# A change to a kernel

A Trainium2 kernel in raw Bass. Each change is traced through the code before it is run; then its result is given, and at the end why.

## The inputs

From the reference program:

~~~python
D_MODEL = 1024
BATCH = 1
SEQ = 512
DEPTH = 2
CTX_LEN = 256
GRID_W = 64
D_MIX = D_MODEL
W_ATTN = D_MIX // 4
W_FOURIER = D_MIX // 4
W_CONV = D_MIX // 4
W_POOL = D_MIX // 4
HEAD_DIM = 64
N_Q_HEADS = W_ATTN // HEAD_DIM
N_KV_HEADS = 2
Q_PER_KV = N_Q_HEADS // N_KV_HEADS
N_FOURIER_HEADS = 4
FOURIER_HEAD_DIM = W_FOURIER // N_FOURIER_HEADS
CONV_WIDTH = 31
POOL_WINDOWS = (2, 4, 8, 16)
POOL_GROUP = W_POOL // len(POOL_WINDOWS)
D_FF = -(-(8 * D_MODEL) // (3 * 256)) * 256
ROPE_THETA = 10000.0
Q_BLOCK = 128
EPS = 1e-6
ATTN_SCALE = HEAD_DIM ** -0.5
OFF_Q = 0
OFF_K = OFF_Q + N_Q_HEADS * HEAD_DIM
OFF_V = OFF_K + N_KV_HEADS * HEAD_DIM
OFF_F = OFF_V + N_KV_HEADS * HEAD_DIM
OFF_C = OFF_F + W_FOURIER
OFF_P = OFF_C + 2 * W_CONV
D_IN = OFF_P + W_POOL
RET_HEADS = 8
RET_DK = 64
RET_DV = 128
RET_CHUNK = 128
CONV_W = 1024
CONV_K = 3
MLA_HEADS = 8
MLA_NOPE = 128
MLA_ROPE = 64
MLA_DV = 128
Q_LORA = 384
KV_LORA = 256
ATTN_BLOCK = 128
ROPE_BASE = 10000.0
def setup_inputs(seed=0):
    out = dict(first_inputs(seed))
    for name, value in second_inputs(seed + 1).items():
        if name != "x":
            out[name + "_2"] = value
    return out
def setup_inputs(seed=0):
    import zlib
    import numpy as np
    out = dict(_drawn_inputs(seed))
    spreads = {}
    factors = {'g_norm1': 3.294,
     'q_norm_g': 8.0,
     'k_norm_g': 8.0,
     'conv_dw_b': 4.54,
     'conv_ln_g': 6.771,
     'conv_ln_b': 6.039,
     'pool_scale': 5.072,
     'post_norm_2': 3.716,
     'even_conv_b_2': 30.727,
     'ret_gn_2': 6.412,
     'q_a_norm_2': 8.0,
     'kv_a_norm_2': 4.925}
    for name, (base, spread) in spreads.items():
        noise = np.random.default_rng([zlib.crc32(name.encode()), seed]).standard_normal(out[name].shape)
        drawn = base * np.exp(spread * noise) if base else spread * noise
        out[name] = __import__('jax').numpy.asarray(drawn.astype(out[name].dtype))
    for name, factor in factors.items():
        out[name] = (out[name] * factor).astype(out[name].dtype)
    return out
~~~

## The kernel

This version passes the check below. Parts that the changes do not touch are left out, as marked.

~~~python
from contextlib import ExitStack
import numpy as np
import concourse.bass as bass
from concourse import mybir
F32 = mybir.dt.float32
F32R = mybir.dt.float32r
I32 = mybir.dt.int32
ALU = mybir.AluOpType
ACT = mybir.ActivationFunctionType
AX = mybir.AxisListType
P = 128
NX, NC = 512, 256
NT = NX + NC
DC = 8
FH = 11
EPS = 1e-6
RAW = 4
SBUF_END = 229312
# ... lines 19 to 26 left out
class Gemm:
    def __init__(self, name, kc, n, j0, at):
        self.name, self.kc, self.n, self.j0, self.at = name, kc, n, j0, at
def plan():
    gemms, used = [], {}
    j = 0
    for name, kc, n in (
        [x for l in range(2) for x in (
            (f"win{l}", 8, 13), (f"wout{l}", 8, 8),
# ... lines 36 to 42 stand in the diff
        j += n
    return gemms
GEMMS = plan()
GEMM = {g.name: g for g in GEMMS}
MOD_FIRST = 16
MOD_ALL = 40
MOD_STARTS = (0, MOD_FIRST, 40, 62, 70, 92)
JMOD = GEMM["wout0"].j0 + 2
# ... lines 51 to 57 left out
def _par_layout():
    at = 0
# ... lines 60 to 73 left out
def _con_layout():
    at = 0
# ... lines 76 to 81 left out
def wait(eng, sem, value):
    if isinstance(value, int) and value <= 0:
        return
    eng.wait_ge(sem, value)
def build_program(nc, d):
    stack = ExitStack()
    with stack:
        base = nc.sbuf_base
        top = [(base + 63) // 64 * 64]
        def at(name, shape, dt, offset):
            return nc.alloc_sbuf_tensor_at(name, [P, shape], dt, offset=offset)
# ... lines 93 to 97 left out
        X = Xf[:, :].rearrange("p (c t) -> p c t", c=DC)
        xhi_t, xlo_t = sb("operand_hi", DC * NT, F32R), sb("operand_lo", DC * NT, F32R)
        XH = xhi_t[:, :].rearrange("p (c t) -> p c t", c=DC)
        XL = xlo_t[:, :].rearrange("p (c t) -> p c t", c=DC)
# ... lines 102 to 106 left out
        cosT, sinT = sb("cosT", NX), sb("sinT", NX)
# ... lines 108 to 111 left out
        region = top[0]
        silu_c = at("silu_c", 2 * DC * P, F32, SBUF_END - 8 * DC * P)
        mod_half = [cosT, sinT]
        def pa(name):
            a, w = PAR[name]
            return par[:, a:a + w]
        def co(name):
            a, w = CON[name]
            return con[:, a:a + w]
# ... lines 121 to 136 left out
        wf = smallw[:, 0:512].rearrange("p (k m) -> p k m", k=2)
        wpw = smallw[:, 512:1024].rearrange("p (k m) -> p k m", k=2)
        wpl = smallw[:, 1024:1280].rearrange("p (k m) -> p k m", k=2)
        zone = top[0] = max(top[0], region + 24 * NX * 4)
        W = [sb(f"work{s}", NT) for s in range(8)]
# ... lines 142 to 148 stand in the diff
        HL = hlo_t[:, :].rearrange("p (c t) -> p c t", c=FH)
        fsilu, fh = sb("ffn_silu", NT), sb("ffn_h", NT)
        endB = top[0]
        phase()
        QK = sb("ret_qk", 8 * NX)[:, :].rearrange("p (c t) -> p c t", c=8)
        VE = sb("ret_v", 4 * 1024)[:, :].rearrange("p (b f) -> p b f", b=4)
        RT = sb("ret_r", 8 * NX)[:, :].rearrange("p (c t) -> p c t", c=8)
        MH = at("mix_hi", 8 * NX, F32R, region)[:, :].rearrange("p (c t) -> p c t", c=8)
        ML = at("mix_lo", 8 * NX, F32R, region + 8 * NX * 4)[:, :].rearrange("p (c t) -> p c t", c=8)
        Y = at("layer_y", 8 * NX, F32, region + 16 * NX * 4)[:, :].rearrange("p (c t) -> p c t", c=8)
        assert zone >= top[0]
        decay = [at(f"decay{s}", NX, F32, zone + s * NX * 4) for s in range(2)]
        scT = [at(f"scoresT{s}", 1280, F32, zone + (2 * NX + 1280 * s) * 4) for s in range(2)]
        ce_c, ce_u, ce_y, ce_s, ce_z = (at(n, NX + 2, F32, zone + i * 2112) for i, n in enumerate(("ce_c", "ce_u", "ce_y", "ce_s", "ce_z")))
# ... lines 163 to 166 left out
        VO = sb("v_lat", 4 * 1024)[:, :].rearrange("p (b f) -> p b f", b=4)
        SG = sb("silu_gate", 8 * NX)[:, :].rearrange("p (c t) -> p c t", c=8)
        QR = X[:, :, NX:NT]
        kr = sb("k_rope", NX)
# ... lines 171 to 182 stand in the diff
        M0, M1, MM = ps("misc0", 1024), ps("misc1", 512), ps("misc2", 512)
        def sem(name):
            return stack.enter_context(nc.semaphore(name))
        raw_landed = [sem(f"raw_landed{s}") for s in range(RAW)]
        hi_ready, lo_ready = sem("hi_ready"), sem("lo_ready")
        panel_done = sem("panel_done")
        bank_free = [sem("bank_free0"), sem("bank_free1")]
        mod_step, afac_ready, c_ready, c_landed = sem("mod_step"), sem("afac_ready"), sem("c_ready"), sem("c_landed")
        half_landed = [sem("half_landed0"), sem("half_landed1")]
        par_landed, x_landed, small_landed = sem("par_landed"), sem("x_landed"), sem("small_landed")
        rope_landed, out_landed = sem("rope_landed"), sem("out_landed")
        sq_ready, sq_used, sd_ready, rs_ready = sem("sq_ready"), sem("sq_used"), sem("sd_ready"), sem("rs_ready")
        square_ready, square_added = sem("square_ready"), sem("square_added")
        t_ready = sem("t_ready")
        operand_hi, operand_lo = sem("operand_hi"), sem("operand_lo")
# ... lines 198 to 204 stand in the diff
        probs_ready, probsT_ready, probsT_copied, pv_done = (
            sem("probs_ready"), sem("probsT_ready"), sem("probsT_copied"), sem("pv_done"))
        gated = sem("gated")
        ln_sum, ln_centered, ln_scaled, ln_act, pool_ready = (
            sem("ln_sum"), sem("ln_centered"), sem("ln_scaled"), sem("ln_act"), sem("pool_ready"))
        h_hi, h_lo = sem("h_hi"), sem("h_lo")
        decay_landed, ret_scores, ret_masked, ret_pv, ret_copied, ret_normed = (
            [sem("decay_landed0"), sem("decay_landed1")], sem("ret_scores"), sem("ret_masked"), sem("ret_pv"), sem("ret_copied"), sem("ret_normed"))
        ce_tick, trig = sem("ce_tick"), sem("trig")
        def where(g, i, u):
            jj = g.j0 + u
# ... lines 216 to 227 left out
        def freed(eng, j):
            wait(eng, bank_free[j % 2], j // 2 + 1)
# ... lines 230 to 253 left out
        def _(sp):
# ... lines 255 to 257 left out
            def mod_panel(k):
# ... lines 259 to 263 left out
                sp.dma_start(raw[r % RAW][:, 0:DC * P], d["wmod"][k]).then_inc(raw_landed[r % RAW], 16)
            def panels(name, first=0, stop=None):
                g = GEMM[name]
                def body(i, u):
# ... lines 268 to 277 left out
                    sp.dma_start(raw[slot][:, 0:g.kc * P], d[f"w{g.kc}"][g.at + 4 * i + u]).then_inc(raw_landed[slot], 16)
# ... lines 279 to 281 left out
            sp.dma_start(X[:, :, :], d["xt"]).then_inc(x_landed, 16)
# ... lines 283 to 293 left out
            for c in range(DC):
                sp.wait_ge(resid_ready, DC + c + 1)
                sp.dma_start(d["out"][:, c, :], X[:, c, 0:NX]).then_inc(out_landed, 16)
            sp.wait_ge(out_landed, 16 * DC)
# ... lines 298 to 308 left out
        def _(pe):
            n = dict(sq=0, inst=0, op=0, rope=0, unit=0, turn=0, added=0, direct=0, spread=0)
            xh, xl = (lambda k: XH[:, k, :]), (lambda k: XL[:, k, :])
            def big(name, xh, xl, width, ready=0, after=None, ready_sem=operand_lo):
                g = GEMM[name]
                def body(i, u):
                    j, b, used, _, _ = where(g, i, u)
                    p = 4 * i + u
                    pe.wait_ge(lo_ready, j + 1)
                    wait(pe, bank_free[b], used)
                    first = isinstance(p, int) and p == 0
                    tw = width(p) if callable(width) else width
                    segs = [s for s in SEGS if s[0] < tw]
                    for k in range(g.kc):
                        if first:
                            wait(pe, ready_sem, ready - g.kc + k + 1)
                        for q, (w, a) in enumerate(((whi, xh(k)), (whi, xl(k)), (wlo, xh(k)))):
                            for t0, tn in segs:
                                mm = pe.matmul(G[b][:, t0:t0 + tn], w[b][:, k * P:(k + 1) * P], a[:, t0:t0 + tn],
                                               start=(k == 0 and q == 0), stop=(k == g.kc - 1 and q == 2))
                    mm.then_inc(panel_done, 1)
                    if after is not None:
                        after(p)
                each_panel(pe, g, body)
            def sum_squares(nchunks, width, sq_tiles, by_head=False, total=None):
                h, nb = (2, width // P) if by_head else (1, width // P)
                sel = co("half") if by_head else ones[:, 0:1]
                wait(pe, sd_ready, n["inst"])
                if total is not None:
                    n["added"] += DC - 1
                    pe.wait_ge(square_added, n["added"])
                for c in range(nchunks):
                    if total is None:
                        n["direct"] += 1
                        pe.wait_ge(sq_ready, n["direct"])
                    square = sq_tiles[n["sq"] % 2] if total is None else total
                    for tb in range(nb):
                        mm = pe.matmul(MM[:, h * tb:h * tb + h], square[:, tb * P:(tb + 1) * P], sel,
                                       start=(c == 0 and tb == 0), stop=(c == nchunks - 1 and tb == nb - 1),
                                       skip_group_check=True)
                    mm.then_inc(sq_used, 1)
                    n["sq"] += 1
                n["inst"] += 1
            def spread_roots(width, sq_tiles, free=None):
                pe.wait_ge(rs_ready, n["spread"] + 1)
                if free is not None:
                    free()
                r = sq_tiles[2 + n["spread"] % 2]
                for tb in range(width // P):
                    mm = pe.transpose(M0[:, tb * P:(tb + 1) * P], r[:, tb * P:(tb + 1) * P], ident)
                mm.then_inc(rb_ready, 1)
                n["spread"] += 1
            def rms(nchunks, width, sq_tiles, by_head=False, free=None, total=None):
                sum_squares(nchunks, width, sq_tiles, by_head, total)
                spread_roots(width, sq_tiles, free)
# ... lines 364 to 378 left out
            def rotate(chunk, perm):
                wait(pe, rope_done, n["rope"])
                o = M1[:, 0:NX] if len(chunk.shape) == 2 else M1[:, 0:NX].rearrange("p (a t) -> p a t", a=2)
                pe.matmul(o, perm, chunk, start=True, stop=True).then_inc(rot_ready, 1)
                n["rope"] += 1
# ... lines 384 to 420 left out
            for l in range(2):
# ... lines 422 to 427 left out
                def qk_norm(p, l=l):
                    if 2 <= p - 3 <= 5:
                        sum_squares(1, win_width(l, p - 1), W, True)
                    if 2 <= p - 4 <= 5:
                        spread_roots(win_width(l, p - 2), W, lambda: wait(pe, qk_normed, 4 * l + p - 6))
# ... lines 433 to 444 left out
                nb = width // P
                fb = 6 * l
                for tb in range(nb):
                    wait(pe, ft_copied, fb + tb - 1)
                    for c in range(2):
                        mm = pe.matmul(M0[:, 512 * (tb % 2) + 256 * c:512 * (tb % 2) + 256 * c + 256],
                                       PR[:, c, tb * P:(tb + 1) * P], dftd, start=True, stop=True)
                    mm.then_inc(ft_ready, 1)
                freed(pe, g.j0 + g.n - 1)
# ... lines 454 to 466 stand in the diff
                for m in range(2):
                    small_product(l, lambda k, m: wf[:, k, m * P:(m + 1) * P], lambda k, s: PR[:, k, segs[s][0]:segs[s][0] + segs[s][1]],
                                  segs, 2, m)
                wait(pe, operand_lo, n["op"])
                pe.wait_ge(rope_done, n["rope"])
# ... lines 472 to 499 left out
                for half in range(2):
                    big(f"fin{l}{half}", xh, xl, width, ready=n["op"])
                    big(f"fout{l}{half}", lambda k: HH[:, k, :], lambda k: HL[:, k, :], width,
                        ready=FH * (2 * l + half + 1), ready_sem=h_lo)
# ... lines 504 to 506 left out
            def turn_value(name, j):
                freed(pe, j)
                turn((vfD if name == "ov" else vfE)[j % 2], NX // P, lambda: wait(pe, turn_copied, n["turn"] - 1))
# ... lines 510 to 516 left out
            pe.wait_ge(rope_done, n["rope"])
# ... lines 518 to 536 left out
            def head_norm(p):
                if 1 <= p <= 7:
                    spread_roots(NX, W, lambda: wait(pe, ret_normed, p))
                if p <= 6:
                    sum_squares(1, NX, W)
            sum_squares(1, NX, W)
            spread_roots(NX, W)
            sum_squares(1, NX, W)
            big("eg", xh, xl, NX, ready=n["op"], after=lambda p: head_norm(p + 1))
            n["op"] += 8
            big("eout0", lambda k: MH[:, k, :], lambda k: ML[:, k, :], NX, ready=n["op"])
            big("econv", xh, xl, NX, ready=n["op"])
            n["op"] += 8
            big("eout1", lambda k: MH[:, k, :], lambda k: ML[:, k, :], NX, ready=n["op"])
            rms(1, NX, W, total=W[1])
# ... lines 552 to 568 stand in the diff
            pe.wait_ge(rope_done, n["rope"])
            def score2(unit, o):
                h, q0, _, nk = unit
                part = slice(64 * (h % 2), 64 * (h % 2) + 64)
                yield pe.matmul(o[:, 0:nk], QN[:, h, q0:q0 + P], KN[:, h, 0:nk], start=True, stop=False)
                piece = QR[part, 2 * (h // 2) + q0 // 256, q0 % 256:q0 % 256 + P]
                yield pe.matmul(o[:, 0:nk], piece, kr[part, 0:nk], start=False, stop=True)
            attention(units2, score2, lambda h, kb: VO[:, kb, h * P:(h + 1) * P],
                      lambda h, q0: (M1, MM)[h % 2][:, q0:q0 + P], (dprobs, dprobsT), 2)
            big("oout", xh, xl, NX, ready=n["op"])
            rms(1, NX, WY, total=WY[1])
        @block.scalar
        def _(act):
            n = dict(sq=0, squared=0, added=0, inst=0, op=0, mp=0, t=0, unit=0, turn=0)
            eps = co("eps")
            def high(j_static, rnd):
# ... lines 585 to 588 left out
                nc.scalar.activation(whi[j_static % 2][:, 0:w], raw[j_static % RAW][:, 0:w], ACT.Copy).then_inc(hi_ready, 1)
            def stage(name, evac=None, after=None):
                g = GEMM[name]
                def body(i, u):
                    j, b, _, _, _ = where(g, i, u)
                    act.wait_ge(panel_done, j + 1)
                    if evac is not None:
                        evac(i, u, G[b], bank_free[b])
                    js = g.j0 + u + (4 * i if isinstance(i, int) else 4)
                    high(js + 2, (g.j0 + u + 2) // RAW + i + ring_shift(js + 2))
                    if after is not None:
                        after(i, u)
                each_panel(act, g, body)
            def rms(sources, width, Wt, ready):
                for c, src in enumerate(sources):
                    ready(c)
                    wait(act, sq_used, n["sq"] - 1)
                    nc.scalar.activation(Wt[n["sq"] % 2][:, 0:width], src, ACT.Square).then_inc(sq_ready, 1)
                    n["sq"] += 1
            def square(c, src, width, tile, total, ready):
# ... lines 609 to 611 left out
                nc.scalar.activation((total if c == 0 else tile)[:, 0:width], src, ACT.Square).then_inc(square_ready, 1)
                n["added"] += c > 0
                n["sq"] += c == DC - 1
            def root(width, dim, heads=1):
                act.wait_ge(sq_used, n["sq"])
                wait(act, rs_ready, n["inst"] - 1)
                k, a = heads * width // P, 12 * (n["inst"] % 2)
                nc.scalar.activation(rootT[:, a:a + k], MM[:, 0:k], ACT.Sqrt, bias=eps,
                                     scale=1.0 / dim).then_inc(sd_ready, 1)
                n["inst"] += 1
            def high_operand(dst, src, scale=None):
                if scale is None:
                    nc.scalar.activation(dst, src, ACT.Copy).then_inc(operand_hi, 1)
                else:
                    nc.scalar.activation(dst, src, ACT.Copy, scale=scale).then_inc(operand_hi, 1)
                n["op"] += 1
            def norm_mod(l, which, width):
                root(width, 1024)
                if l == 0 and which == 0:
                    high(0, ring_shift(0))
                    high(1, ring_shift(0))
                for c in range(DC):
                    act.wait_ge(t_ready, n["t"] + 1)
                    n["t"] += 1
                    for s, (t0, tn) in enumerate([s for s in SEGS if s[0] < width]):
                        m = 2 * ((24 if which else 0) + c) + s
                        ins = nc.scalar.activation(XH[:, c, t0:t0 + tn], W[4 + c % 4][:, t0:t0 + tn], ACT.Identity,
# ... lines 639 to 650 stand in the diff
                high_operand(dst[:, 0:width], src[:, 0:width], scale)
            def attention(units, scale, tiles, finish):
                ends = head_ends(units)
                base = n["unit"]
                def exps(i):
# ... lines 656 to 661 left out
                def copies(i):
# ... lines 663 to 665 left out
                    nc.scalar.activation(tiles[1][i % 2][:, 0:nk], M0[:, 0:nk], ACT.Copy).then_inc(probsT_copied, 1)
# ... lines 667 to 680 left out
            nc.scalar.activation(silu_c[:, :], silu_c[:, :], ACT.Silu).then_inc(c_ready, 1)
            act.wait_ge(par_landed, 32)
            act.wait_ge(x_landed, 16)
            for l in range(2):
# ... lines 685 to 689 left out
                act.dma_start(cosT[:, :], d["cosx"]).then_inc(rope_landed, 16)
                act.dma_start(sinT[:, :], d["sinx"]).then_inc(rope_landed, 16)
                act.dma_start(smallw[:, :], d["small"][l]).then_inc(small_landed, 16)
                def win_out(i, u, src, free, l=l, segs=segs):
# ... lines 694 to 708 left out
                    ins.then_inc(free, 1)
                def qk_norm(i, u, l=l):
                    p = 4 * i + u
                    if 5 <= p <= 8:
                        root(win_width(l, p - 1), 64, 2)
                    if 4 <= p <= 7:
                        tw = win_width(l, p)
                        rms([PR[:, p - 2, 0:tw]], tw, W, lambda _: freed(act, GEMM[f"win{l}"].j0 + p))
                    if p == 11:
                        n["turn"] += 1
                        act.wait_ge(turned, n["turn"])
                        nc.scalar.activation(vtok[:, 0:NT], M0[:, 0:NT], ACT.Copy).then_inc(turn_copied, 1)
# ... lines 721 to 738 stand in the diff
                for m in range(2):
                    mix_out(small_out(l, m), XH[:, 2 + m, :], width)
                def finish1(h, q0, qn):
                    part = slice(64 * (h % 2), 64 * (h % 2) + 64)
                    high_operand(XH[part, h // 2, q0:q0 + qn], M1[part, 0:qn])
                attention(units1(l), 0.125, (W[0:2], W[2:4]), finish1)
                act.wait_ge(ln_centered, l + 1)
                rms([acc[:, c, 0:width] for c in range(2)], width, W, lambda c: None)
                root(width, 256)
                for c in range(2):
                    act.wait_ge(ln_scaled, 2 * l + c + 1)
                    nc.scalar.activation(acc[:, c, 0:width], acc[:, c, 0:width], ACT.Silu, scale=pa(f"lng{l}")[:, c:c + 1],
                                         bias=pa(f"lnb{l}")[:, c:c + 1]).then_inc(ln_act, 1)
# ... lines 752 to 759 left out
                for half in range(2):
                    g = GEMM[f"fin{l}{half}"]
                    def silu(i, u, src, free, g=g):
                        if u % 2 == 0:
                            wait(act, bank_free[(g.j0 + u - 1) % 2], (g.j0 + u - 1) // 2 + 2 * i + 1)
                            nc.scalar.activation(fsilu[:, 0:width], src[:, 0:width], ACT.Silu).then_inc(free, 1)
                    def hidden(i, u, g=g):
                        if u % 2:
                            _, b, used, _, _ = where(g, i, u)
                            act.wait_ge(bank_free[b], used + 1)
                            nc.scalar.activation(HH[:, 2 * i + u // 2, 0:width], fh[:, 0:width], ACT.Copy).then_inc(h_hi, 1)
# ... lines 771 to 781 left out
                    stage(g.name, silu, hidden_and_mod)
                    def mod_and_square(i, u, half=half):
                        if l == 0:
                            mod_load(i, u, 22 + 30 * half, 4 if half else 8)
                        if half:
                            chunk_square(4 * i + u, GEMM[f"fout{l}1"], width, fsilu, fh)
# ... lines 788 to 798 stand in the diff
                def out(i, u, src, free):
                    nc.scalar.activation(tiles[(GEMM[name].j0 + u) % 2][:, 0:NX], src[:, 0:NX], ACT.Copy).then_inc(free, 1)
                def by_token(p):
                    act.wait_ge(turned, n["turn"] + 1)
                    nc.scalar.activation(dst[:, :, p * P:(p + 1) * P],
                                         M0[:, 512 * (n["turn"] % 2):512 * (n["turn"] % 2) + 512].rearrange("p (b f) -> p b f", b=4),
                                         ACT.Copy).then_inc(turn_copied, 1)
                    n["turn"] += 1
                stage(name, out, lambda i, u: by_token(4 * i + u - 1) if 4 * i + u else None)
                by_token(7)
            value_stage("ev", vfE, VE)
            for h in range(8):
                act.wait_ge(ret_pv, h + 1)
                nc.scalar.activation(RT[:, h, :], (M1, MM)[h % 2][:, 0:NX], ACT.Copy).then_inc(ret_copied, 1)
# ... lines 813 to 815 left out
            def head_square(h):
                rms([RT[:, h, :]], NX, W, lambda _: act.wait_ge(ret_copied, 8))
# ... lines 818 to 821 left out
            def eg_out(i, u, src, free):
                wait(act, t_ready, n["t"] - 1)
                nc.scalar.activation(W[4 + u % 2][:, 0:NX], src[:, 0:NX], ACT.Silu).then_inc(free, 1)
            def eg_high(i, u):
# ... lines 826 to 830 left out
                act.wait_ge(t_ready, n["t"] + 1)
# ... lines 832 to 836 left out
            def ce_out(i, u, src, free):
                if u == 3:
                    wait(act, t_ready, t0 + i)
                    nc.scalar.activation(ce_s[:, 0:NX], src[:, 0:NX], ACT.Silu).then_inc(free, 1)
            def ce_high(i, u):
                if u == 3:
                    act.wait_ge(t_ready, t0 + i + 1)
                    nc.scalar.activation(MH[:, i, :], ce_z[:, 0:NX], ACT.Copy).then_inc(operand_hi, 1)
            stage("econv", ce_out, ce_high)
            n["t"] += 8
            n["op"] += 8
            stage("eout1", None, lambda i, u: square(4 * i + u, Y[:, 4 * i + u, :], NX, W[0], W[1],
# ... lines 849 to 864 stand in the diff
                    nc.scalar.activation(QN[:, p, :], src[:, 0:NX], ACT.Copy).then_inc(free, 1)
                else:
                    nc.scalar.activation(QR[:, 2 * (p - 8):2 * (p - 8) + 2, :],
                                         src[:, 0:NX].rearrange("p (a t) -> p a t", a=2), ACT.Copy).then_inc(free, 1)
# ... lines 869 to 875 stand in the diff
                gates[0] += 1
                act.wait_ge(gated, gates[0])
                high_operand(XH[:, h, 0:NX], SG[:, h, :])
            attention(units2, 192.0 ** -0.5, (dprobs, dprobsT), finish2)
            stage("oout", None, lambda i, u: square(4 * i + u, Y2[:, 4 * i + u, :], NX, WY[0], WY[1],
                                                    lambda c: freed(act, GEMM["oout"].j0 + c)))
            root(NX, 1024)
        @block.vector
        def _(dve):
            n = dict(inst=0, op=0, t=0, step=0, rope=0, unit=0, squared=0, added=0, spread=0)
# ... lines 886 to 912 left out
            def low_operand(dst, src, hi, scale=None):
                dve.wait_ge(operand_hi, n["op"] + 1)
                if scale is None:
                    ins = nc.vector.tensor_tensor(dst, src, hi.bitcast(F32), ALU.subtract)
                else:
                    ins = nc.vector.scalar_tensor_tensor(dst, src, scale, hi.bitcast(F32), ALU.mult, ALU.subtract)
                ins.then_inc(operand_lo, 1)
                n["op"] += 1
            def norm_mod(l, which, width):
                r = invert(width, W)
                ws = [s for s in SEGS if s[0] < width]
                def low(c):
# ... lines 925 to 932 left out
                for c in range(DC):
                    if c >= 4:
                        dve.wait_ge(operand_lo, n["op"] - 1)
                    for s, (t0, tn) in enumerate(ws):
                        a = 16 * which + 8 * s + c
                        ins = nc.vector.scalar_tensor_tensor(W[4 + c % 4][:, t0:t0 + tn], X[:, c, t0:t0 + tn], afac[:, a:a + 1],
                                                             r[:, t0:t0 + tn], ALU.mult, ALU.mult)
                    ins.then_inc(t_ready, 1)
                    n["t"] += 1
# ... lines 942 to 948 stand in the diff
                    if c < k:
                        wait(dve, operand_lo, n["op"] - (1 if c < 2 else 0))
                        nc.vector.scalar_tensor_tensor(Wt[6 + c % 2][:, 0:NX], sources[c], gain[:, c:c + 1], r,
# ... lines 952 to 958 stand in the diff
                    t = Wt[4 + c % 2][:, 0:NX]
                    link(nc.vector.scalar_tensor_tensor(t, Yt[:, c, :], gain[:, c:c + 1], r, ALU.mult, ALU.mult))
                    nc.vector.tensor_tensor(X[:, c, 0:NX], X[:, c, 0:NX], t, ALU.add).then_inc(resid_ready, 1)
            def rope(chunk, tmp, three=False):
                view = (lambda a: a.rearrange("p (a t) -> p a t", a=2)) if three else (lambda a: a)
                dve.wait_ge(rot_ready, n["rope"] + 1)
                n["rope"] += 1
                link(nc.vector.tensor_tensor(view(tmp), view(M1[:, 0:NX]), view(sinT[:, :]), ALU.mult))
                link(nc.vector.tensor_tensor(chunk, chunk, view(cosT[:, :]), ALU.mult))
                nc.vector.tensor_tensor(chunk, chunk, view(tmp), ALU.add).then_inc(rope_done, 1)
# ... lines 969 to 987 left out
            def ring_mod(k):
                r = mod_ring(k)
                src = raw[r % RAW]
# ... lines 991 to 1059 left out
            for l in range(2):
# ... lines 1061 to 1166 left out
                for half in range(2):
                    g = GEMM[f"fin{l}{half}"]
                    def hidden(i, u, g=g, l=l, half=half):
# ... lines 1170 to 1176 left out
                        dve.wait_ge(bank_free[1 - b], (g.j0 + u - 1) // 2 + 2 * i + 1)
# ... lines 1178 to 1187 left out
                              (lambda p, half=half: half_mod(0, p, 22 + 30 * half, 4 if half else 8)) if l == 0 else None,
                              (width, fsilu, fh) if half else None)
                freed(dve, last(f"fout{l}1"))
                freed(dve, last(f"fout{l}1") - 1)
# ... lines 1192 to 1198 stand in the diff
            tau = (6.28125, 0.0019350051879882812, 3.019915981956753e-07)
            link(nc.vector.tensor_copy(ang, sinT[:, :].bitcast(I32)))
            link(nc.vector.tensor_scalar(ang, ang, co("inv"), None, ALU.mult))
            for s in range(2):
# ... lines 1203 to 1211 left out
                nc.vector.tensor_scalar(r, r, 3.1415925, -3.1415925, ALU.min, ALU.max).then_inc(trig, 1)
            dve.wait_ge(act_step, 2)
# ... lines 1214 to 1216 left out
            for h in range(8):
# ... lines 1218 to 1220 left out
                for jb, c0, cn in RET_AT:
                    src = G[h % 2][:, c0:c0 + cn] if c0 < 1024 else M0[:, 512 * (h % 2):512 * (h % 2) + cn]
# ... lines 1223 to 1230 left out
            for p in range(8):
# ... lines 1232 to 1237 left out
                nc.vector.tensor_tensor(W[6 + p % 2][:, 0:NX], W[4 + p % 2][:, 0:NX], RT[:, p, :], ALU.mult).then_inc(t_ready, 1)
# ... lines 1239 to 1248 left out
            def short_conv(i, u):
# ... lines 1250 to 1252 left out
                if u == 0:
                    dve.wait_ge(t_ready, t0 + i)
                    nc.vector.tensor_copy(ce_c[:, 0:NX], G[b][:, 0:NX]).then_inc(bank_free[b], 1)
                elif u == 1:
                    dve.wait_ge(bank_free[1 - b], (g.j0 + u - 1) // 2 + 2 * i + 1)
# ... lines 1258 to 1269 left out
                else:
                    dve.wait_ge(bank_free[1 - b], (g.j0 + u - 1) // 2 + 2 * i + 1)
                    dve.wait_ge(bank_free[b], used + 1)
                    dve.wait_ge(operand_lo, op0 + i)
                    nc.vector.tensor_tensor(ce_z[:, 0:NX], ce_c[:, 0:NX], ce_s[:, 0:NX], ALU.mult).then_inc(t_ready, 1)
# ... lines 1275 to 1279 left out
            g = GEMM["eout1"]
            freed(dve, last("eout0"))
            freed(dve, last("eout0") - 1)
            for p in range(8):
                j, b = g.j0 + p, (g.j0 + p) % 2
                dve.wait_ge(panel_done, j + 1)
                nc.vector.tensor_tensor(Y[:, p, :], G[b][:, 0:NX], Y[:, p, :], ALU.add).then_inc(bank_free[b], 1)
                add_square(p, NX, W[0], W[1])
            freed(dve, last("eout1"))
# ... lines 1289 to 1301 stand in the diff
                nc.vector.tensor_tensor(SG[:, h, :], o[:, 0:NX], SG[:, h, :], ALU.mult).then_inc(gated, 1)
                low_operand(XL[:, h, 0:NX], SG[:, h, :], XH[:, h, 0:NX])
            attention(units2, 192.0 ** -0.5, (dprobs, dprobsT), finish2, True)
            g = GEMM["oout"]
            for p in range(8):
                j, b = g.j0 + p, (g.j0 + p) % 2
# ... lines 1308 to 1310 left out
            freed(dve, last("oout"))
# ... lines 1312 to 1315 left out
def panel(w, cols):
    w = np.asarray(w)[:, cols]
    return w.reshape(-1, P, P).transpose(1, 0, 2).reshape(P, -1)
def panels(inp):
    by = {}
    def add(name, items):
        g = GEMM[name]
        assert len(items) == g.n, name
        by.setdefault(g.kc, []).extend(items)
    run = lambda a: np.arange(a, a + P)
    for l in range(2):
# ... lines 1327 to 1332 left out
        for half in range(2):
            add(f"fin{l}{half}", [panel(inp["w_ffn_in"][l], run(2 * FH * P * s + (FH * half + i) * P))
                                  for i in range(FH) for s in range(2)])
            add(f"fout{l}{half}", [panel(inp["w_ffn_out"][l][FH * P * half:FH * P * (half + 1)], run(P * m)) for m in range(8)])
    w = inp["even_w_in_2"][0]
    add("eqk", [panel(w, run(P * c)) for c in range(8)])
    add("ev", [panel(w, run(1024 + P * c)) for c in range(8)])
    add("eg", [panel(w, run(2048 + P * c)) for c in range(8)])
    add("eout0", [panel(inp["even_w_out_2"][0][0:1024], run(P * m)) for m in range(8)])
    add("econv", [panel(w, run(at + P * c)) for c in range(8) for at in (4096, 5120, 3072, 6144)])
# ... lines 1343 to 1349 stand in the diff
        + [panel(w, np.concatenate([r0 + 192 * 2 * c, r0 + 192 * (2 * c + 1)])) for c in range(4)])
    w = inp["w_kvb_2"][0]
    add("ok", [panel(w, run(256 * h)) for h in range(8)])
    add("ov", [panel(w, run(256 * h + P)) for h in range(8)])
    add("oout", [panel(inp["odd_w_out_2"][0], run(P * m)) for m in range(8)])
# ... lines 1355 to 1378 left out
def constants():
# ... lines 1380 to 1387 left out
    perm1, perm2 = np.zeros((P, P)), np.zeros((P, P))
# ... lines 1389 to 1429 left out
def kernel(**inputs):
# ... lines 1431 to 1437 left out
    for l in range(2):
        small[l, :, 0:512] = inp["w_fourier"][l].reshape(2, P, 256).transpose(1, 0, 2).reshape(P, 512)
        small[l, :, 512:1024] = inp["w_conv_pw"][l].reshape(2, P, 256).transpose(1, 0, 2).reshape(P, 512)
        for q in range(4):
            part, at = 64 * (q % 2), 1024 + P * (q // 2) + 64 * (q % 2)
# ... lines 1443 to 1461 left out
~~~

## The check

Each version is built for the chip and then run in the instruction-level simulator with its race detector on. The run must end, and the outputs must be finite and agree with the reference within bounds. A version can fail by a data race, a semaphore race, a deadlock, NaN or inf, wrong values, a read of memory that it has not written, or a refusal by the build. The simulator fills memory that was never written with NaN and refuses most reads of bytes that still belong to an earlier tile.

## Change 1, to the kernel above

~~~diff
--- before.py
+++ after.py
@@ -36,7 +36,7 @@
             (f"fin{l}0", 8, 2 * FH), (f"fout{l}0", FH, 8),
             (f"fin{l}1", 8, 2 * FH), (f"fout{l}1", FH, 8))]
         + [("eqk", 8, 8), ("ev", 8, 8), ("eg", 8, 8), ("eout0", 8, 8), ("econv", 8, 32), ("eout1", 8, 8),
-           ("oin", 8, 14), ("oq", 3, 12), ("ok", 2, 8), ("ov", 2, 8), ("oout", 8, 8)]
+           ("oin", 8, 6), ("ogate", 8, 8), ("oq", 3, 12), ("ok", 2, 8), ("ov", 2, 8), ("oout", 8, 8)]
     ):
         gemms.append(Gemm(name, kc, n, j, used.get(kc, 0)))
         used[kc] = used.get(kc, 0) + n
@@ -142,7 +142,7 @@
         endA = top[0]
         pB = at("pool_b", PP_W, F32, zone + 5120 * 4)
         ftok = at("fourier_tok", 6 * 512, F32, zone)
-        dft = [at(f"dft{s}", 1024, F32, zone + (3072 + 1024 * s) * 4) for s in range(2)]
+        dft = [at(f"dft{s}", 1024, F32, zone + (3072 + 1024 * s) * 4) for s in range(3)]
         phase()
         hhi_t, hlo_t = sb("hidden_hi", FH * NT, F32R), sb("hidden_lo", FH * NT, F32R)
         HH = hhi_t[:, :].rearrange("p (c t) -> p c t", c=FH)
@@ -171,12 +171,16 @@
         dprobs = [sb(f"dprobs{s}", NX) for s in range(2)]
         dprobsT = [sb(f"dprobsT{s}", NX) for s in range(2)]
         vfD = dprobs
+        LQH, LQL = (at(f"latent_q_{x}", 3 * NX, F32R, region + 16 * NX * 4 + x_at * 4)[:, :].rearrange("p (c t) -> p c t", c=3)
+                    for x, x_at in (("hi", 0), ("lo", 3 * NX)))
+        LKH, LKL = (at(f"latent_kv_{x}", 2 * NX, F32R, SBUF_END - 8 * DC * P + x_at * 4)[:, :].rearrange("p (c t) -> p c t", c=2)
+                    for x, x_at in (("hi", 0), ("lo", 2 * NX)))
         LAT = at("latent", 5 * NX, F32, region + 8 * NX * 4)[:, :].rearrange("p (c t) -> p c t", c=5)
         WL = [at(f"work_latent{s}", NX, F32, region + s * NX * 4) for s in range(8)]
         WY = [at(f"work_out{s}", NX, F32, region + (8 + s) * NX * 4) for s in range(8)]
         Y2 = at("layer_y2", 8 * NX, F32, region)[:, :].rearrange("p (c t) -> p c t", c=8)
         endD = top[0]
-        assert max(endA, endB) <= SBUF_END - 8 * DC * P and endD <= SBUF_END
+        assert max(endA, endB, endD) <= SBUF_END - 8 * DC * P
         def ps(name, width):
             return stack.enter_context(nc.psum_tensor(name, [P, width], F32))
         G = [ps("prod0", 1024), ps("prod1", 1024)]
@@ -198,7 +202,7 @@
         resid_ready = sem("resid_ready")
         conv_tick, dve_step, act_step = sem("conv_tick"), sem("dve_step"), sem("act_step")
         ft_ready, ft_copied, dft_landed, dft_used, fy_copied = (
-            sem("ft_ready"), sem("ft_copied"), [sem("dft_landed0"), sem("dft_landed1")], sem("dft_used"), sem("fy_copied"))
+            sem("ft_ready"), sem("ft_copied"), [sem("dft_landed0"), sem("dft_landed1"), sem("dft_landed2")], sem("dft_used"), sem("fy_copied"))
         mp_ready, rb_ready, turned, turn_copied = sem("mp_ready"), sem("rb_ready"), sem("turned"), sem("turn_copied")
         qk_normed, rot_ready, rope_done = sem("qk_normed"), sem("rot_ready"), sem("rope_done")
         scores_ready, negmax_ready, exp_done = sem("scores_ready"), sem("negmax_ready"), sem("exp_done")
@@ -454,13 +458,13 @@
                 freed(pe, g.j0 + g.n - 2)
                 for tb in range(nb):
                     pe.wait_ge(ft_copied, fb + tb + 1)
-                    pe.wait_ge(dft_landed[tb % 2], 16 * ((fb + tb) // 2 + 1))
+                    pe.wait_ge(dft_landed[tb % 3], 16 * (2 * l + tb // 3 + 1))
                     t0, tn = SEGS[tb // 4]
                     lastb = tb == 3 or tb == 5
                     for c in range(2):
                         for q in range(2):
                             mm = pe.matmul(G[c][:, t0:t0 + tn], ftok[:, tb * 512 + c * 256 + q * P:tb * 512 + c * 256 + (q + 1) * P],
-                                           dft[tb % 2][:, q * tn:(q + 1) * tn], start=(tb in (0, 4) and q == 0),
+                                           dft[tb % 3][:, q * tn:(q + 1) * tn], start=(tb in (0, 4) and q == 0),
                                            stop=(lastb and q == 1))
                     mm.then_inc(dft_used, 1)
                 pe.wait_ge(fy_copied, 2 * (l + 1))
@@ -552,17 +556,26 @@
             rms(DC, NX, W, free=lambda: pe.wait_ge(resid_ready, DC))
             n["op"] += DC
             big("oin", xh, xl, NX, ready=n["op"])
-            freed(pe, GEMM["oin"].j0 + 5)
-            rms(3, NX, WL)
-            rms(2, NX, WL, free=lambda: pe.wait_ge(t_ready, 8 * DC + 3))
+            def latent_norm(p):
+                if p in (0, 2):
+                    sum_squares(3 - p // 2, NX, WL)
+                elif p == 1:
+                    spread_roots(NX, WL)
+                elif p == 3:
+                    spread_roots(NX, WL, lambda: pe.wait_ge(t_ready, 8 * DC + 3))
+                elif p == 4:
+                    freed(pe, GEMM["oin"].j0 + 5)
+                    rotate(kr[:, 0:NX], co("perm2"))
+            big("ogate", xh, xl, NX, ready=n["op"], after=latent_norm)
             n["op"] += 5
-            rotate(kr[:, 0:NX], co("perm2"))
-            big("oq", xh, xl, NX, ready=n["op"] - 2)
-            for c in range(4):
-                freed(pe, GEMM["oq"].j0 + 8 + c)
-                rotate(QR[:, 2 * c:2 * c + 2, :], co("perm2"))
-            big("ok", lambda k: XH[:, 3 + k, :], lambda k: XL[:, 3 + k, :], NX, ready=n["op"])
-            big("ov", lambda k: XH[:, 3 + k, :], lambda k: XL[:, 3 + k, :], NX, ready=n["op"],
+            big("oq", lambda k: LQH[:, k, :], lambda k: LQL[:, k, :], NX, ready=n["op"] - 2)
+            kvh, kvl = (lambda k: LKH[:, k, :]), (lambda k: LKL[:, k, :])
+            def rotate_query(p):
+                if p % 2 == 0:
+                    freed(pe, GEMM["oq"].j0 + 8 + p // 2)
+                    rotate(QR[:, p:p + 2, :], co("perm2"))
+            big("ok", kvh, kvl, NX, ready=n["op"], after=rotate_query)
+            big("ov", kvh, kvl, NX, ready=n["op"],
                 after=lambda p: turn_value("ov", GEMM["ov"].j0 + p - 1) if p else None)
             turn_value("ov", last("ov"))
             pe.wait_ge(turn_copied, n["turn"])
@@ -639,12 +652,11 @@
                                                    bias=pa(f"mod{l}")[:, m:m + 1])
                     ins.then_inc(operand_hi, 1)
                     n["op"] += 1
-            def norm_plain(sources, dim, Wt, dst):
-                root(NX, dim)
-                for c in range(len(sources)):
+            def normed_high(dst, Wt):
+                for c in range(len(dst)):
                     act.wait_ge(t_ready, n["t"] + 1)
                     n["t"] += 1
-                    high_operand(XH[:, dst + c, 0:NX], Wt[6 + c % 2][:, 0:NX])
+                    high_operand(dst[c], Wt[6 + c % 2][:, 0:NX])
             def mix_out(src, dst, width, scale=None):
                 act.wait_ge(mp_ready, n["mp"] + 1)
                 n["mp"] += 1
@@ -721,18 +733,20 @@
                 stage(f"win{l}", win_out, qk_norm)
                 nb, fb = width // P, 6 * l
                 act.wait_ge(rope_done, 4 * (l + 1))
-                for tb in range(2):
-                    act.dma_start(dft[tb][:, 0:1024], d["dftx"][tb]).then_inc(dft_landed[tb % 2], 16)
+                def table_load(tb):
+                    if tb < 4:
+                        act.dma_start(dft[tb % 3][:, 0:1024], d["dftx"][tb]).then_inc(dft_landed[tb % 3], 16)
+                    else:
+                        act.dma_start(dft[tb % 3][:, 0:512], d["dftc"][tb - 4]).then_inc(dft_landed[tb % 3], 16)
+                for tb in range(3):
+                    table_load(tb)
                 for tb in range(nb):
                     act.wait_ge(ft_ready, fb + tb + 1)
                     nc.scalar.activation(ftok[:, tb * 512:(tb + 1) * 512], M0[:, 512 * (tb % 2):512 * (tb % 2) + 512],
                                          ACT.Copy).then_inc(ft_copied, 1)
-                for tb in range(2, nb):
-                    act.wait_ge(dft_used, fb + tb - 1)
-                    if tb < 4:
-                        act.dma_start(dft[tb % 2][:, 0:1024], d["dftx"][tb]).then_inc(dft_landed[tb % 2], 16)
-                    else:
-                        act.dma_start(dft[tb % 2][:, 0:512], d["dftc"][tb - 4]).then_inc(dft_landed[tb % 2], 16)
+                for tb in range(3, nb):
+                    act.wait_ge(dft_used, fb + tb - 2)
+                    table_load(tb)
                 act.wait_ge(dft_used, fb + nb)
                 for c in range(2):
                     nc.scalar.activation(PR[:, c, 0:width], G[c][:, 0:width], ACT.Copy).then_inc(fy_copied, 1)
@@ -788,11 +802,15 @@
                     stage(f"fout{l}{half}", None, mod_and_square)
             act.wait_ge(rope_done, 8)
             act.dma_start(sinT[:, :].bitcast(I32), d["pos"]).then_inc(rope_landed, 16)
-            norm_plain([X[:, c, 0:NX] for c in range(DC)], 1024, W, 0)
-            act.wait_ge(trig, 2)
-            nc.scalar.activation(sinT[:, :], W[0][:, 0:NX], ACT.Sin).then_inc(act_step, 1)
-            nc.scalar.activation(cosT[:, :], W[1][:, 0:NX], ACT.Sin).then_inc(act_step, 1)
-            stage("eqk", lambda i, u, src, free: nc.scalar.activation(QK[:, 4 * i + u, :], src[:, 0:NX], ACT.Copy).then_inc(free, 1))
+            root(NX, 1024)
+            normed_high([XH[:, c, 0:NX] for c in range(DC)], W)
+            def sines(i, u):
+                if 4 * i + u == 5:
+                    act.wait_ge(trig, 2)
+                    nc.scalar.activation(sinT[:, :], W[0][:, 0:NX], ACT.Sin).then_inc(act_step, 1)
+                    nc.scalar.activation(cosT[:, :], W[1][:, 0:NX], ACT.Sin).then_inc(act_step, 1)
+            stage("eqk", lambda i, u, src, free: nc.scalar.activation(QK[:, 4 * i + u, :], src[:, 0:NX], ACT.Copy).then_inc(free, 1),
+                  sines)
             for h in range(2):
                 act.dma_start(decay[h][:, :], d["decay"][h]).then_inc(decay_landed[h], 16)
             def value_stage(name, tiles, dst):
@@ -849,16 +867,25 @@
                                                      lambda c: freed(act, GEMM["eout1"].j0 + c)))
             root(NX, 1024)
             rms([X[:, c, 0:NX] for c in range(DC)], NX, W, lambda c: act.wait_ge(resid_ready, c + 1))
-            norm_plain([X[:, c, 0:NX] for c in range(DC)], 1024, W, 0)
+            root(NX, 1024)
+            normed_high([XH[:, c, 0:NX] for c in range(DC)], W)
             def oin_out(i, u, src, free):
                 p = 4 * i + u
-                dst = LAT[:, p, :] if p < 5 else kr[:, 0:NX] if p == 5 else SG[:, p - 6, :]
-                nc.scalar.activation(dst, src[:, 0:NX], ACT.Silu if p > 5 else ACT.Copy).then_inc(free, 1)
+                nc.scalar.activation(LAT[:, p, :] if p < 5 else kr[:, 0:NX], src[:, 0:NX], ACT.Copy).then_inc(free, 1)
             stage("oin", oin_out)
             rms([LAT[:, c, :] for c in range(3)], NX, WL, lambda c: None)
-            norm_plain([LAT[:, c, :] for c in range(3)], 384, WL, 0)
-            rms([LAT[:, c, :] for c in range(3, 5)], NX, WL, lambda c: None)
-            norm_plain([LAT[:, c, :] for c in range(3, 5)], 256, WL, 3)
+            def latent_norm(i, u):
+                p = 4 * i + u
+                if p == 0:
+                    root(NX, 384)
+                    rms([LAT[:, c, :] for c in range(3, 5)], NX, WL, lambda c: None)
+                elif p == 2:
+                    root(NX, 256)
+                    normed_high([LQH[:, c, :] for c in range(3)], WL)
+                elif p == 4:
+                    normed_high([LKH[:, c, :] for c in range(2)], WL)
+            stage("ogate", lambda i, u, src, free: nc.scalar.activation(SG[:, 4 * i + u, :], src[:, 0:NX], ACT.Silu).then_inc(free, 1),
+                  latent_norm)
             def oq_out(i, u, src, free):
                 p = 4 * i + u
                 if p < 8:
@@ -869,7 +896,6 @@
             act.wait_ge(operand_lo, n["op"])
             stage("oq", oq_out)
             stage("ok", lambda i, u, src, free: nc.scalar.activation(KN[:, 4 * i + u, :], src[:, 0:NX], ACT.Copy).then_inc(free, 1))
-            act.wait_ge(rope_done, 8 + 8 + 5)
             value_stage("ov", vfD, VO)
             gates = [0]
             def finish2(h, q0, qn):
@@ -942,7 +968,7 @@
                     if c:
                         low(c - 1)
                 low(DC - 1)
-            def norm_plain(sources, gain, Wt, dst):
+            def norm_plain(sources, gain, Wt, high, low):
                 r = invert(NX, Wt)
                 k = len(sources)
                 for c in range(k + 1):
@@ -952,7 +978,7 @@
                                                        ALU.mult, ALU.mult).then_inc(t_ready, 1)
                         n["t"] += 1
                     if c:
-                        low_operand(XL[:, dst + c - 1, 0:NX], Wt[6 + (c - 1) % 2][:, 0:NX], XH[:, dst + c - 1, 0:NX])
+                        low_operand(low[:, c - 1, 0:NX], Wt[6 + (c - 1) % 2][:, 0:NX], high[:, c - 1, 0:NX])
             def norm_post(Yt, gain, Wt):
                 r = invert(NX, Wt)
                 for c in range(DC):
@@ -1192,7 +1218,7 @@
                 if l == 0:
                     modulation(1, 0)
                     modulation(1, 1)
-            norm_plain([X[:, c, 0:NX] for c in range(DC)], pa("pre")[:, 0:8], W, 0)
+            norm_plain([X[:, c, 0:NX] for c in range(DC)], pa("pre")[:, 0:8], W, XH, XL)
             dve.wait_ge(rope_landed, 80)
             ang, k_, turns = W[4][:, 0:NX], W[5][:, 0:NX], W[6][:, 0:NX]
             magic = 1.5 * 2.0 ** 23
@@ -1289,13 +1315,13 @@
             freed(dve, last("eout1") - 1)
             norm_post(Y, pa("post")[:, 0:8], W)
             dve.wait_ge(resid_ready, 8)
-            norm_plain([X[:, c, 0:NX] for c in range(DC)], pa("pre")[:, 8:16], W, 0)
-            norm_plain([LAT[:, c, :] for c in range(3)], pa("qa"), WL, 0)
-            norm_plain([LAT[:, c, :] for c in range(3, 5)], pa("kva"), WL, 3)
-            rope(kr[:, 0:NX], dprobs[0][:, 0:NX])
+            norm_plain([X[:, c, 0:NX] for c in range(DC)], pa("pre")[:, 8:16], W, XH, XL)
+            norm_plain([LAT[:, c, :] for c in range(3)], pa("qa"), WL, LQH, LQL)
+            norm_plain([LAT[:, c, :] for c in range(3, 5)], pa("kva"), WL, LKH, LKL)
+            rope(kr[:, 0:NX], dprobsT[0][:, 0:NX])
             for c in range(4):
                 freed(dve, GEMM["oq"].j0 + 8 + c)
-                rope(QR[:, 2 * c:2 * c + 2, :], dprobs[0][:, 0:NX], True)
+                rope(QR[:, 2 * c:2 * c + 2, :], dprobsT[0][:, 0:NX], True)
             def finish2(unit, h, q0, qn):
                 o = (M1, MM)[h % 2]
                 dve.wait_ge(pv_done, unit)
@@ -1343,7 +1369,8 @@
     add("eout1", [panel(inp["even_w_out_2"][0][1024:2048], run(P * m)) for m in range(8)])
     w = inp["odd_w_in_2"][0]
     r0 = np.arange(640, 704)
-    add("oin", [panel(w, c) for c in [run(P * c) for c in range(5)] + [np.concatenate([r0, r0])] + [run(704 + P * c) for c in range(8)]])
+    add("oin", [panel(w, c) for c in [run(P * c) for c in range(5)] + [np.concatenate([r0, r0])]])
+    add("ogate", [panel(w, run(704 + P * c)) for c in range(8)])
     w = inp["w_qb_2"][0]
     r0 = np.arange(128, 192)
     add("oq", [panel(w, run(192 * h)) for h in range(8)]
~~~

### Trace

1. Hunks in order.
 - `plan`: `oin` becomes 6 panels, `ogate` 8; total index unchanged.
 - `dft`: three tables, adding words 5120..6143 from `zone`.
 - LQH/LQL (region+16·NX) and LKH/LKL (the `silu_c` bytes) are new; the assert on `endD` is tighter.
 - `dft_landed` gets a third semaphore; the PE Fourier loop uses tb % 3.
 - PE: latent norms and the `kr` rotation run inside `ogate`, the query rotations inside `ok`.
 - ACT: `normed_high`, `table_load`, `sines` after `eqk` panel 5, `latent_norm`; the rope_done wait before `ov` goes.
 - DVE: `norm_plain` takes high/low views; the rope temporary becomes `dprobsT[0]`.
 - Host panels are split alike.

2. Panel indices. 6 + 8 = 14, and both GEMMs have kc 8, so later j0 and `at` values are unchanged. The host adds 6 items and then 8, satisfying `len(items) == g.n`. The SP list of names and the low-weight producer are in left-out lines, so nothing is concluded there.

3. Table counts. Layer 0 with six blocks loads slot 0 at tb 0 and 3, slot 1 at 1 and 4, slot 2 at 2 and 5. The PE waits 16·(2l + tb//3 + 1): 16 at tb 0, 32 at tb 3 and tb 5, and 48 at layer 1's tb 0. Each slot has one load in flight. Reloading tb 3 waits `dft_used >= fb+1`, the release of tb 0; tb 5 waits fb+3, the release of tb 2. The counts close.

4. Table bytes. dft[2] starts at `zone + (3072 + 2048) * 4`, which is `zone + 5120 * 4`. Two lines above it is `pB = at("pool_b", PP_W, F32, zone + 5120 * 4)`. The start is identical. Does something separate them in time? The printed gate on the load is `act.wait_ge(rope_done, 4 * (l + 1))`; dft[2] now loads at once after it, where formerly nothing was loaded over pool_b. The old address of pool_b is exactly the end of dft[1], which fits simultaneous life. The DVE pool code is left out, so its position relative to the fourth rope is unseen. This is a strong suspicion, not a proof.

5. Latent buffers. LQH and LQL take 2·3·512 words from region+16·NX, ending at region+22·NX, below `zone` at region+24·NX or more. That is Y's place; DVE's `norm_post(Y…)` precedes the norm that writes WL, and ACT writes LQH only after `t_ready`, so Y is dead. VO probably lies there later; its first copy follows `ov` panels, which PE issues after `oq`, and matmuls complete in order. LKH and LKL take 4·512·4 = 8192 bytes, exactly `silu_c`'s size. Modulation is finished in the layers, and the assert keeps phase D below them. `endD`'s total cannot be formed because several allocations are left out.

6. Could `ogate` deadlock? ACT's third latent square waits for the first sum, issued by PE after panel 0; panel 0 needs weights that ACT made during `oin`. ACT after panel 0: root waits three sums, then two squares need only sums 2 and 3. PE after panel 1 spreads once DVE's `invert_roots` has passed. PE after panel 2 sums two squares already made. ACT after panel 2 does root, then `normed_high` on three t's, enabled by PE's panel 1 spread. DVE then inverts again; PE after panel 3 waits `t_ready >= 8*DC+3`, so M0's readers are past. ACT after panel 4 takes the last two. Each panel's `high(js + 2)` comes before its hook, so PE never lacks weights for the next panel. No cycle.

7. Removed rope_done wait. It kept ACT's `vfD = dprobs` writes off the rope temporary in dprobs[0]. The temporary is now dprobsT[0], first written by attention copies, after the PE line `pe.wait_ge(rope_done, n["rope"])`. `rotate_query` at p = 0, 2, 4, 6 covers QR 0..7. Operand counts for `oq` (n − 2) and `ok` (n) match three then two lows. Closed.

8. Moved sines. They read `W[0]` (zone words 0..511) and `W[1]` (768..1279). After `eqk`, ACT issues `act.dma_start(decay[h][:, :], …)` into zone words 0..511 and 512..1023. Both overlap those reads. Which wait proves the Sin instructions finished before that DMA? Before the change, eqk's later weight copies followed the sines on ACT, and waiting for their `panel_done` proved completion. Now the sines follow panel 5. Panel 6 uses weights copied at ACT's panel 4; panel 7 uses those copied at panel 5 by `high`, before the hook. PE panel 7 needs panel 5's bank, also released before the hook. ACT's copies at panels 6 and 7 serve `ev`, whose panels are not awaited before the DMA. `act_step` is awaited only by DVE.

9. Does ACT's program order close it? The Trainium skill's PSUM page says the sequencer waits for earlier instructions to be dispatched, not completed. The DMA writes through other engines. So the decay load is unordered with the Sin reads on the printed lines.

10. Trig inputs otherwise: the move is safe for `eqk`, whose matmuls do not use cosT or sinT, and DVE still waits `act_step >= 2` before the ropes.

11. Weighing. Two overlaps lack a closing wait: dft[2] on pool_b, reached first in layer 0 but dependent on unseen DVE order, and decay on W[0]/W[1], visible entirely in printed lines. Both are data races. The rest of the rearrangement closes. The forecast is a race report, with some chance that the pool code ends before the fourth rope and that the detector credits ACT order to its DMA.

Verdict before the run: it fails with a data race (chance of passing: 36 in 100).

### Result

The version failed with a data race.

~~~text
RaceCondition: Single-core race (core 0)
WRITE(decay0_99) without proper synchronization with prior op READ(work0_76) which is Activation instruction #674, but this WRITE is only synchronized with Activation instructions through #673. The current op is SDMA packets on HWDGE queue of Activation (qActDynamicHW) engines 0,1,2,3,4,5,6,7,8,9,10,11,12,13,14,15 (#129 on engine 0).
Prior Instruction I-12113 : ACT Activation wait:S[trig]>=2 out=[dt.float32@sinT_63_set:[[512, 128], [1, 512]]] in=[dt.float32@work0_76_set:[[768, 128], [1, 512]], 0, 1, 0] func=ActivationFunctionType.Sin  update:S[act_step]++1
Current Instruction I-12123 : ACT DMACopy out=[dt.float32@decay0_99_set:[[512, 128], [1, 512]]] in=[dt.float32@in_decay_set:[[512, 128], [1, 512]]] queue=qActDynamicHW mode=Copy oob_is_err=True cce_op=AluOpType.bypass single_packet=False ant_dge_precooked=True  update:S[decay_landed0]+=16
~~~

## Trying a fix

Step 8 found this fault. Activation #674, I-12113, is the `Sin` into `sinT` reading `work0`; I-12123 writes `decay0` over those bytes with coverage through #673 only. `decay1` likewise overlaps `W[1]`. ACT itself must await both `act_step` increments before either load, which keeps the sines at panel 5.

~~~diff
--- before.py
+++ after.py
@@ -812,4 +812,5 @@
             stage("eqk", lambda i, u, src, free: nc.scalar.activation(QK[:, 4 * i + u, :], src[:, 0:NX], ACT.Copy).then_inc(free, 1),
                   sines)
+            act.wait_ge(act_step, 2)
             for h in range(2):
                 act.dma_start(decay[h][:, :], d["decay"][h]).then_inc(decay_landed[h], 16)
~~~

Each `Sin` raises `act_step` on completion, so a wait for 2 covers the reads of `W[0]` and `W[1]` before both decay loads. Both increments precede the wait on ACT and need only `trig`, already awaited, so no cycle arises. No bytes are added. The remaining risk is a hidden fault later, in the latent buffers over old regions, the norms inside `ogate` or the dropped `rope_done` wait, whose traced counts close but whose addresses partly rest on left-out lines. Chance of passing: 85 in 100.

The patched version passed the check.

The run confirms that awaiting both `act_step` increments cures the fault, and that no later fault hid behind it in the simulator; a chip was not tried. The patch undoes nothing of the change. It gives up the overlap of the decay loads with the end of the sines, and `decay[0]` waits for the second `Sin` too, although only `decay[1]` overlaps what that one reads. That part was not tested alone.

## Why change 1 failed

The rule, from the Trainium skill's PSUM and DMA pages: a DMA issued from the ACT queue is ordered after an activation only by a wait that proves its completion or an explicit drain.

The kernel before the change ran both sines before `stage("eqk", ...)`, so later `panel_done` waits covered them.

A chip is exposed too: the sequencer waits only for dispatch and the transfer runs on SDMA engines, so decay values could enter the sine inputs. Whether it would strike on a chip is not run.

The trace in hindsight. The forecast was right. Step 8 decided it, tracing panel 7's inputs back to before the hook, and step 9 stated the missing order; the message confirms both.

Step 11 is false in "Two overlaps lack a closing wait: dft[2] on pool_b, reached first in layer 0", and so in "Both are data races"; only the decay overlap is one. The patched version keeps that placement of `dft[2]` and clears the race detector, so that overlap is ordered; the order with the pool code lies in left-out lines. Step 4 called it a suspicion and rested on those lines. The failing run also ends the doubt whether the detector credits ACT's program order to its DMA: it does not.

To carry over. When an activation is moved later past panel work, recheck each DMA, on the same queue or another, that overwrites its inputs or touches its output: find the wait before the DMA that proves that activation complete, since earlier waits may have covered it only by its old position.
